# A change to a kernel

A Trainium2 kernel in raw Bass. Each change is traced through the code before it is run; then its result is given, and at the end why.

## The inputs

From the reference program:

~~~python
D_MODEL = 1024
BATCH = 1
SEQ = 1024
DEPTH = 1
DEC_BATCH = 8
DEC_SEQ = 1
PAST_LEN = 1024
PAGE_SIZE = 128
DA_HEADS = 4
DA_QK_DIM = 64
DA_V_DIM = 2 * DA_QK_DIM
FX_HEADS = 8
FX_DIM = 64
DA_Q_COLS = DA_HEADS * 2 * DA_QK_DIM
DA_K_COLS = DA_HEADS * 2 * DA_QK_DIM
DA_V_COLS = DA_HEADS * DA_V_DIM
FX_COLS = FX_HEADS * FX_DIM
D_IN = DA_Q_COLS + DA_K_COLS + DA_V_COLS + 3 * FX_COLS + FX_HEADS
MIX_WIDTH = DA_HEADS * DA_V_DIM + FX_HEADS * FX_DIM
D_FF = 2816
CONV_W = 3
ROPE_THETA = 10000.0
Q_BLOCK = 128
NORM_EPS = 1e-6
kernel_name = "hymba_diff_fox_convffn_step"
_drawn_inputs = setup_inputs
def setup_inputs(seed: int = 0) -> dict:
    key = jax.random.key(seed)
    ks = iter(jax.random.split(key, 40))
    f32 = jnp.float32
    nrm = lambda shape, s=1.0: jax.random.normal(next(ks), shape, f32) * s
    n_pages = PAST_LEN // PAGE_SIZE
    n_pool = (DEC_BATCH * n_pages * 5) // 4
    perm = jax.random.permutation(next(ks), n_pool)[:DEC_BATCH * n_pages]
    page_table = perm.reshape(DEC_BATCH, n_pages).astype(jnp.int32)
    return {
        "x_prompt": nrm((BATCH, SEQ, D_MODEL)),
        "x_sample": nrm((DEC_BATCH, DEC_SEQ, D_MODEL)),
        "cache_diff_k": nrm((DEPTH, n_pool, PAGE_SIZE, DA_HEADS, 2 * DA_QK_DIM)),
        "cache_diff_v": nrm((DEPTH, n_pool, PAGE_SIZE, DA_HEADS, DA_V_DIM)),
        "cache_fox_k": nrm((DEPTH, n_pool, PAGE_SIZE, FX_HEADS, FX_DIM)),
        "cache_fox_v": nrm((DEPTH, n_pool, PAGE_SIZE, FX_HEADS, FX_DIM)),
        "cache_fox_logf": jax.nn.log_sigmoid(3.0 + nrm((DEPTH, n_pool, PAGE_SIZE, FX_HEADS))),
        "state_ffn_conv": nrm((DEPTH, DEC_BATCH, CONV_W - 1, D_FF)),
        "page_table": page_table,
        "attn_pre_g": 1.0 + nrm((DEPTH, D_MODEL), 0.02),
        "w_in": nrm((DEPTH, D_MODEL, D_IN), D_MODEL ** -0.5),
        "b_f": 3.0 + nrm((DEPTH, FX_HEADS), 0.1),
        "lam_q1": nrm((DEPTH, DA_QK_DIM), 0.1),
        "lam_k1": nrm((DEPTH, DA_QK_DIM), 0.1),
        "lam_q2": nrm((DEPTH, DA_QK_DIM), 0.1),
        "lam_k2": nrm((DEPTH, DA_QK_DIM), 0.1),
        "subln_g": 1.0 + nrm((DEPTH, DA_V_DIM), 0.02),
        "w_o": nrm((DEPTH, MIX_WIDTH, D_MODEL), MIX_WIDTH ** -0.5),
        "attn_post_g": 1.0 + nrm((DEPTH, D_MODEL), 0.02),
        "ffn_pre_g": 1.0 + nrm((DEPTH, D_MODEL), 0.02),
        "w_gate": nrm((DEPTH, D_MODEL, D_FF), D_MODEL ** -0.5),
        "w_up": nrm((DEPTH, D_MODEL, D_FF), D_MODEL ** -0.5),
        "conv_w": nrm((DEPTH, CONV_W, D_FF), CONV_W ** -0.5),
        "conv_b": nrm((DEPTH, D_FF), 0.02),
        "w_down": nrm((DEPTH, D_FF, D_MODEL), D_FF ** -0.5),
        "ffn_post_g": 1.0 + nrm((DEPTH, D_MODEL), 0.02),
    }
def setup_inputs(seed=0):
    import zlib
    import numpy as np
    out = dict(_drawn_inputs(seed))
    spreads = {}
    factors = {'lam_q2': 8.0,
     'subln_g': 3.59,
     'attn_post_g': 3.51,
     'ffn_pre_g': 2.781,
     'conv_b': 5.025,
     'ffn_post_g': 16.997,
     'cache_fox_logf': 2.99}
    for name, (base, spread) in spreads.items():
        noise = np.random.default_rng([zlib.crc32(name.encode()), seed]).standard_normal(out[name].shape)
        drawn = base * np.exp(spread * noise) if base else spread * noise
        out[name] = __import__('jax').numpy.asarray(drawn.astype(out[name].dtype))
    for name, factor in factors.items():
        out[name] = (out[name] * factor).astype(out[name].dtype)
    return out
~~~

## The kernel

This version passes the check below. Parts that the changes do not touch are left out, as marked.

~~~python
import math
from contextlib import ExitStack
import numpy as np
import concourse.bass as bass
from concourse import mybir
F32 = mybir.dt.float32
F32R = mybir.dt.float32r
BF16 = mybir.dt.bfloat16
I32 = mybir.dt.int32
ALU = mybir.AluOpType
ACT = mybir.ActivationFunctionType
AX = mybir.AxisListType.X
P = 128
D = 1024
KC = D // P
SEQ = 1024
NT = SEQ // P
DB = 8
TOK = SEQ + DB
THIRD = TOK // 3
PAGES = 8
PAST = PAGES * P
NPOOL = DB * PAGES * 5 // 4
MAPS = 8
HD = 64
GRP = MAPS * HD
FF = 2816
FC = FF // P
EPS = 1e-6
LAM_INIT = 0.8 - 0.6 * math.exp(0.0)
SCALE = HD ** -0.5
NEG = -1e37
THETA = 10000.0
LO_ROW = 32
QA, KA, QF, KF, VA, VF = range(6)
BLOCK_COL = {QA: 0, KA: 512, VA: 1024, QF: 1536, KF: 2048, VF: 2560}
ORDER = [QA, QF, KA, KF, VA, VF]
F_COL = 3072
C_ID, C_MASK, C_SUFFIX, C_ONES, C_HM, C_SELB, C_SIGN, C_ROPE, C_SELH = (
    0, 128, 256, 384, 512, 1024, 1032, 1040, 1040 + 9 * P)
C_END = C_SELH + MAPS * P
# ... lines 42 to 61 left out
        at = C_ROPE + t * P
# ... lines 63 to 70 left out
    def __init__(self, nc, base):
        self.nc, self.base, self.n, self.made = nc, base, 0, {}
    def at(self, off, name, cols, dt=F32):
        assert off + (2 if dt == BF16 else 4) * cols <= 212800, (name, off + 4 * cols)
        key = (off, name, cols, dt)
        if key not in self.made:
            self.made[key] = self._make(off, name, cols, dt)
        return self.made[key]
    def _make(self, off, name, cols, dt):
        self.n += 1
        return self.nc.alloc_sbuf_tensor_at(f"{name}_{self.n}", [P, cols], dt, offset=self.base + off)
def view(tensor, **dims):
    names = list(dims)
    return tensor[:, :].rearrange("p (%s) -> p %s" % (" ".join(names), " ".join(names)),
                             **{n: dims[n] for n in names[:-1]})
HT_BYTES = 4 * KC * TOK
R_HI, R_LO = 0, HT_BYTES
R_ID = 2 * HT_BYTES + 512
R_SMALL = R_ID + 512
R_F = R_SMALL + 256
R_PT = R_F + 864
R_OS = R_SMALL + 1408
R_FREE = R_OS + 4 * D
R_LF = R_OS + 1024
R_OT = 4 * (12 * SEQ + 4 * SEQ)
R_WO = R_FREE + 4 * NT * D
R_ZS = R_FREE + 4 * (4 * KC * GRP + 6 * GRP + 6 * GRP + (NT + 1) * P + KC * P)
R_SCORES = R_ZS + 4 * (6 * GRP + 8 * GRP)
R_ROPE = R_ZS - 4 * (KC * P + (NT + 1) * P)
R_TMP = R_ROPE - 8 * GRP
def project(nc, io, place):
# ... lines 102 to 107 left out
    w_lo = view(place.at(o, "w_lo", 2 * KC * GRP, F32R), s=2, k=KC, n=GRP); o += 8 * KC * GRP
    RAW = 3
    raw = view(place.at(o, "w_raw", RAW * 2 * GRP), s=RAW, k=2, n=GRP); o += 4 * RAW * 2 * GRP
    zst = view(place.at(o, "z_stage", 2 * GRP), s=2, n=GRP); o += 8 * GRP
    zraw = view(place.at(o, "z_raw", 2 * GRP), s=2, n=GRP); o += 8 * GRP
    tmp = view(place.at(o, "rope_tmp", 2 * GRP), s=2, n=GRP); o += 8 * GRP
    rope = view(place.at(o, "rope", (NT + 1) * P), t=NT + 1, n=P); o += 4 * (NT + 1) * P
    hsp = view(place.at(o, "h_sample", KC * P, F32R), k=KC, m=P); o += 4 * KC * P
    assert o == R_ZS
    zs = view(place.at(o, "z_sample", 6 * GRP), g=6, n=GRP); o += 4 * 6 * GRP
    KP = 4
    kpage = view(place.at(o, "k_page", KP * 2 * GRP), s=KP, n=2 * GRP)
    XS = 2
    x_sb = view(place.at(o, "x", XS * D), s=XS, n=D)
    xn = view(place.at(o + 8 * D, "xn", 2 * D), s=2, n=D)
    g_bc = place.at(o + 24 * D, "g_bc", D); o += 4 * KP * 2 * GRP
    assert o == R_SCORES
    scores = place.at(o, "scores", DB * PAGES * 16); o += 4 * DB * PAGES * 16
    qbc = view(place.at(o, "q_bc", 2 * 2 * GRP), s=2, n=2 * GRP); o += 16 * GRP
    small = place.at(R_SMALL, "small", 64)
    ssq, ms, rstd, expo, b_f = (small[:, 9 * n:9 * n + 9] for n in range(5))
    b_f = b_f[:, 0:MAPS]
    f_sb = place.at(R_F, "f_tmp", 3 * (NT + 1) * MAPS)
    junk = scores
    ptab = io["pt_sb"]
    w_v = io["w_in"].rearrange("(k p) n -> p k n", p=P)
    sem = lambda n: io["ctx"].enter_context(nc.semaphore("a_" + n))
    consts_in, ssq_done, ms_done, rstd_done = map(sem, ["consts_in", "ssq_done", "ms_done", "rstd_done"])
    x_in = [sem(f"x_in{s}") for s in range(XS)]
    xn_done, tr_done, hi_done, lo_done = map(sem, ["xn_done", "tr_done", "hi_done", "lo_done"])
    raw_in = [sem(f"raw_in{s}") for s in range(RAW)]
    w_hi_done, w_lo_done, proj_done, evac, rope_step = map(sem, ["w_hi_done", "w_lo_done", "proj_done", "evac", "rope_step"])
    z_done, z_copy = map(sem, ["z_done", "z_copy"])
    stored = [sem("stored0"), sem("stored1")]
    zs_stored, qs_stored = map(sem, ["zs_stored", "qs_stored"])
    qbc_in = [sem("qbc_in0"), sem("qbc_in1")]
    kp_in = [sem(f"kp_in{s}") for s in range(KP)]
    mult_done, red_done, zeroed = map(sem, ["mult_done", "red_done", "zeroed"])
    lf_in = sem("lf_in")
    io["loads_through"] = [(s, 32 * (DB * PAGES // KP)) for s in kp_in] + [(s, 16 * (24 // RAW)) for s in raw_in]
    lf = view(place.at(R_LF, "lf_pages", DB * PAGES * MAPS), g=DB * PAGES, h=MAPS)
    f_prod, ft_done = map(sem, ["f_prod", "ft_done"])
    f_in, wf_done, f_done, f_step, f_stored = map(sem, ["f_in", "wf_done", "f_done", "f_step", "f_stored"])
    PS = io["PS"]
    wf_hi = w_hi[:, 1, 0, 0:KC * MAPS].rearrange("p (k n) -> p k n", n=MAPS)
    wf_lo = w_lo[:, 1, 0, 0:KC * MAPS].rearrange("p (k n) -> p k n", n=MAPS)
    ft = qbc[0:MAPS, :, :].rearrange("p s n -> p (s n)")[:, 0:TOK]
    wf_raw = tmp[:, 0, 0:KC * MAPS].rearrange("p (k n) -> p k n", n=MAPS)
    NS = NT + 1
    steps = [(i, t) for i in range(6) for t in range(NS)]
    is_rope = lambda i, t: ORDER[i] in (QA, KA)
    uses_zraw = lambda i, t: is_rope(i, t) or t == NT
    zr_count = [0]
# ... lines 161 to 165 left out
    pages_at = {}
    per = -(-DB * PAGES // ((6 - PG0) * NS))
    for n in range(DB * PAGES):
        pages_at.setdefault((PG0 + n // per // NS, n // per % NS), []).append(n)
    with nc.Block() as block:
        @block.sync
        def _(sp):
            def load_x(t):
                if t >= XS:
                    sp.wait_ge(xn_done, t - XS + 1)
                n = P if t < NT else DB
                src = io["x"][t * P:t * P + P, :] if t < NT else io["xs"]
                sp.dma_start(x_sb[0:n, t % XS, :], src).then_inc(x_in[t % XS], 16)
            load_x(0)
            sp.dma_start(g_bc[:, :], io["attn_pre_g"].to_broadcast([P, D])).then_inc(consts_in, 16)
            sp.dma_start(ident[:, :], io["consts"][:, C_ID:C_ID + P]).then_inc(consts_in, 16)
            load_x(1)
            sp.dma_start(wf_raw, w_v[:, :, F_COL:F_COL + MAPS]).then_inc(f_in, 16)
            sp.dma_start(b_f, io["b_f"].to_broadcast([P, MAPS])).then_inc(f_in, 16)
            sp.dma_start(ptab[0:1, :], io["page_table"]).then_inc(consts_in, 16)
            sp.dma_start(rope[:, :, :], io["consts"][:, C_ROPE:C_SELH].rearrange("p (t n) -> p t n", n=P)).then_inc(consts_in, 16)
            def load_w(q):
                i, pair = divmod(q, 4)
                if q >= RAW:
                    sp.wait_ge(w_lo_done, q - RAW + 1)
                c = BLOCK_COL[ORDER[i]]
                sp.dma_start(raw[:, q % RAW, :, :], w_v[:, 2 * pair:2 * pair + 2, c:c + GRP]).then_inc(raw_in[q % RAW], 16)
            for t in range(XS, NS):
                load_x(t)
                if t < XS + RAW:
                    load_w(t - XS)
            for q in range(RAW, 16):
                load_w(q)
            sp.wait_ge(z_done, zr_count[PG0 * NS])
            for n, g in enumerate((QA, QF)):
                sp.dma_start(io["qs_dram"][:, n * GRP:n * GRP + GRP], zs[0:DB, g, :]).then_inc(qs_stored, 16)
            sp.wait_ge(qs_stored, 32)
            def load_page(g):
                b, n = divmod(g, PAGES)
                if n == 0:
                    if b >= 2:
                        sp.wait_ge(mult_done, (b - 1) * PAGES)
                    sp.dma_start(qbc[:, b % 2, :], io["qs_dram"][b:b + 1, :].to_broadcast([P, 2 * GRP])).then_inc(qbc_in[b % 2], 16)
                if g >= KP:
                    sp.wait_ge(red_done, g - KP + 1)
                page = sp.value_load(ptab[0:1, g:g + 1], min_val=0, max_val=NPOOL - 1)
                for kind, cache in enumerate((io["c_dk"], io["c_fk"])):
                    sp.dma_start(kpage[:, g % KP, kind * GRP:(kind + 1) * GRP],
                                 cache[bass.ds(page * P, P), :]).then_inc(kp_in[g % KP], 16)
            sp.wait_ge(consts_in, 64)
            q = 16
            for i, t in steps[PG0 * NS:]:
                while q < 24 and ((q - RAW) // 4 - 1, (q - RAW) % 4) < (i, t):
                    load_w(q)
                    q += 1
                for g in pages_at.get((i, t), []):
# ... lines 222 to 226 left out
            load_value_page = value_pages(io, place)[-1]
            for g in range(VP_EARLY):
                load_value_page(sp, g)
            sp.wait_ge(lf_in, 16 * DB * PAGES)
# ... lines 231 to 233 left out
        def _(pool):
# ... lines 235 to 238 left out
            for t in range(NS):
                n = P if t < NT else DB
                pool.wait_ge(ssq_done, t + 1)
                pool.tensor_scalar(ms[0:n, t:t + 1], ssq[0:n, t:t + 1], 1.0 / D, EPS, ALU.mult, ALU.add).then_inc(ms_done, 1)
                pool.wait_ge(ms_done, t + 1)
                pool.tensor_tensor(rstd[0:n, t:t + 1], ms[0:n, t:t + 1], expo[0:n, t:t + 1], ALU.pow).then_inc(rstd_done, 1)
            pool.wait_ge(consts_in, 64)
            with pool.Fori(0, DB * PAGES) as g:
# ... lines 247 to 249 left out
                b = g // PAGES
                if g % PAGES == 0:
                    pool.wait_ge(qbc_in[b % 2], 16 * (b // 2 + 1))
                pool.wait_ge(kp_in[g % KP], 32 * (g // KP + 1))
                pool.tensor_tensor(kpage[:, g % KP, :], kpage[:, g % KP, :], qbc[:, b % 2, :], ALU.mult).then_inc(mult_done, 1)
        @block.scalar
        def _(act):
            def square(t):
                n = P if t < NT else DB
                act.wait_ge(x_in[t % XS], 16 * (t // XS + 1))
                if t:
                    act.wait_ge(ssq_done, t)
                act.activation(junk[0:n, :], x_sb[0:n, t % XS, :], ACT.Square, accum_out=ssq[0:n, t:t + 1]).then_inc(ssq_done, 1)
            def hi_part(t):
                n = P if t < NT else DB
                for half in range(2):
                    act.wait_ge(tr_done, 2 * t + half + 1)
                    src = PS[:, 4 + 2 * (t % 2) + half, 0:4 * n].rearrange("p (k n) -> p k n", n=n)
                    dst = (ht_hi[:, 4 * half:4 * half + 4, t * P:t * P + n] if t < NT else
                           hsp[:, 4 * half:4 * half + 4, 0:n])
                    if t == NT:
                        act.wait_ge(zeroed, 2)
                        act.activation(ht_hi[:, 4 * half:4 * half + 4, SEQ:], src, ACT.Copy).then_inc(hi_done, 1)
                    act.activation(dst, src, ACT.Copy).then_inc(hi_done, 1)
            def w_split(q):
                i, pair = divmod(q, 4)
                act.wait_ge(raw_in[q % RAW], 16 * (q // RAW + 1))
                if i >= 2:
                    act.wait_ge(proj_done, NS * (i - 1))
                if i == 1:
                    act.wait_ge(f_prod, 1)
                act.activation(w_hi[:, i % 2, 2 * pair:2 * pair + 2, :], raw[:, q % RAW, :, :], ACT.Copy).then_inc(w_hi_done, 1)
            square(0)
            square(1)
            act.wait_ge(f_in, 32)
            act.activation(wf_hi, wf_raw, ACT.Copy).then_inc(wf_done, 1)
            for t in range(2, NS):
                square(t)
                hi_part(t - 2)
                if 4 <= t < 4 + RAW:
                    w_split(t - 4)
            hi_part(NT - 1)
# ... lines 292 to 295 left out
            pending = None
            for j, (i, t) in enumerate(steps):
                blk = ORDER[i]
                act.wait_ge(proj_done, j + 1)
# ... lines 300 to 314 left out
                    def pending(i=i, t=t, j=j, slot=slot, blk=blk):
                        if is_rope(i, t):
                            act.wait_ge(z_done, zr_count[j + 1])
                        else:
                            act.wait_ge(evac, j + 1)
                        dst = (io["q_dram"][t * P:(t + 1) * P, (blk == QF) * GRP:(blk == QF) * GRP + GRP]
                               if blk in (QA, QF) else out_of[blk][t * P:(t + 1) * P, :])
                        act.dma_start(dst, zst[:, slot, :]).then_inc(stored[slot], 16)
                elif blk in outs_of:
                    def pending(i=i, blk=blk):
                        act.wait_ge(z_done, zr_count[(i + 1) * NS])
                        act.dma_start(outs_of[blk], zs[0:DB, blk, :]).then_inc(zs_stored, 16)
# ... lines 327 to 342 left out
        def _(dve):
# ... lines 344 to 350 left out
                    if t < NT:
                        hi, dst = ht_hi_f[:, sl, t * P:t * P + n], ht_lo[:, sl, t * P:t * P + n]
                    else:
                        hi, dst = hsp[:, sl, 0:n].bitcast(F32), hsp[:, sl, LO_ROW:LO_ROW + n]
                    if t == NT:
                        dve.tensor_tensor(ht_lo[:, sl, SEQ:], src, ht_hi_f[:, sl, SEQ:], ALU.subtract)
                    dve.tensor_tensor(dst, src, hi, ALU.subtract).then_inc(lo_done, 1)
            def norm(t):
                n = P if t < NT else DB
                dve.wait_ge(rstd_done, t + 1)
                if t >= 2:
                    dve.wait_ge(tr_done, 2 * t - 2)
                dve.scalar_tensor_tensor(xn[0:n, t % 2, :], x_sb[0:n, t % XS, :], rstd[0:n, t:t + 1], g_bc[0:n, :],
                                         ALU.mult, ALU.mult).then_inc(xn_done, 1)
            norm(0)
            norm(1)
            for t in range(2, NS):
                norm(t)
                lo_part(t - 2)
            lo_part(NT - 1)
            lo_part(NT)
            dve.wait_ge(wf_done, 1)
            dve.tensor_tensor(wf_lo, wf_raw, wf_hi.bitcast(F32), ALU.subtract).then_inc(wf_done, 1)
            def w_split(q):
                i, pair = divmod(q, 4)
                dve.wait_ge(w_hi_done, q + 1)
                sl = (slice(None), i % 2, slice(2 * pair, 2 * pair + 2), slice(None))
                dve.tensor_tensor(w_lo[sl], raw[:, q % RAW, :, :], w_hi[sl].bitcast(F32), ALU.subtract).then_inc(w_lo_done, 1)
            for q in range(4):
                w_split(q)
            rs = 0
            fs = 0
            for j, (i, t) in enumerate(steps):
                blk = ORDER[i]
                n = P if t < NT else DB
# ... lines 386 to 441 left out
        def _(pe):
            pe.wait_ge(consts_in, 64)
            for t in range(NS):
                n = P if t < NT else DB
                pe.wait_ge(xn_done, t + 1)
                for half in range(2):
                    if t >= 2:
                        pe.wait_ge(lo_done, 2 * (t - 2) + half + 1)
                    for k in range(4):
                        c = (4 * half + k) * P
                        ins = pe.transpose(PS[:, 4 + 2 * (t % 2) + half, k * n:k * n + n], xn[0:n, t % 2, c:c + P], ident[0:n, 0:n])
                    ins.then_inc(tr_done, 1)
            pe.wait_ge(lo_done, 2 * NS)
            pe.wait_ge(wf_done, 2)
            for i in range(3):
                for k in range(KC):
                    for n, (w, a) in enumerate(((wf_hi, ht_hi), (wf_lo, ht_hi), (wf_hi, ht_lo))):
                        ins = pe.matmul(PS[0:MAPS, 4 + i, 0:THIRD], w[:, k, :], a[:, k, i * THIRD:(i + 1) * THIRD],
                                        start=(k == 0 and n == 0), stop=(k == KC - 1 and n == 2))
            ins.then_inc(f_prod, 1)
            for j, (i, t) in enumerate(steps):
                if t == 0:
                    pe.wait_ge(w_lo_done, 4 * (i + 1))
# ... lines 465 to 469 left out
                for k in range(KC):
                    for n, (a, w) in enumerate(parts):
                        at = a[:, k, t * P:(t + 1) * P] if t < NT else a[:, k, :]
                        ins = pe.matmul(PS[:, j % 4, :], at, w[:, i % 2, k, :], start=(n == 0 and k == 0),
                                        stop=(n == len(parts) - 1 and k == KC - 1))
                ins.then_inc(proj_done, 1)
                if j == 1:
                    pe.wait_ge(ft_done, 1)
                    for u in range(NS):
                        n = P if u < NT else DB
                        ins = pe.transpose(PS[0:n, 7, u * MAPS:(u + 1) * MAPS], ft[:, u * P:u * P + n], ident[0:MAPS, 0:MAPS])
                    ins.then_inc(f_done, 1)
VP_PLACES = ([R_FREE + 8 * GRP * s for s in range(4)]
             + [R_FREE + 4 * (4 * KC * GRP) + 8 * GRP * s for s in range(3)]
             + [8 * GRP * s for s in range(4)] + [R_WO + 4 * (4 + s) * D for s in range(4)])
VP, VP_EARLY = len(VP_PLACES), 7
def value_pages(io, place):
    slots = [place.at(at, f"v_page{s}", 2 * GRP) for s, at in enumerate(VP_PLACES)]
    if "vp_in" not in io:
        io["vp_in"] = [(io["ctx"].enter_context(io["nc"].semaphore(f"d_vp_in{s}")), 0) for s in range(VP_EARLY + 1)] + io["loads_through"]
    vp_in = io["vp_in"]
    def slot(g):
        return slots[g % VP][:, :]
    def load(sp, g):
        page = sp.value_load(io["pt_sb"][0:1, g:g + 1], min_val=0, max_val=NPOOL - 1)
        for kind, cache in enumerate((io["c_dv"], io["c_fv"])):
            sp.dma_start(slot(g)[:, kind * GRP:(kind + 1) * GRP], cache[bass.ds(page * P, P), :]).then_inc(vp_in[g % VP][0], 16)
    return slot, vp_in, load
def decode_constants(io, place):
    consts = place.at(R_ROPE, "consts", C_ROPE - C_SUFFIX)
    lamv = view(place.at(R_TMP, "lam_vectors", 6 * HD), v=6, n=HD)
    if "d_consts_in" not in io:
        io["d_consts_in"] = io["ctx"].enter_context(io["nc"].semaphore("d_consts_in"))
    def load(sp):
        sp.dma_start(consts[:, :], io["consts"][:, C_SUFFIX:C_ROPE]).then_inc(io["d_consts_in"], 16)
        for n, name in enumerate(("lam_q1", "lam_k1", "lam_q2", "lam_k2")):
            sp.dma_start(lamv[:, n, :], io[name].to_broadcast([P, HD])).then_inc(io["d_consts_in"], 16)
    return consts, lamv, io["d_consts_in"], load
def attention_inputs(io, place):
# ... lines 509 to 516 left out
    if "b_load_in" not in io:
        io["b_load_in"] = [io["ctx"].enter_context(io["nc"].semaphore(f"b_{n}")) for n in ("load_in0", "load_in1", "consts_in")]
    *load_in, consts_in = io["b_load_in"]
    def load_constants(sp):
        sp.dma_start(craw, io["consts"][:, C_ID:C_ID + 2 * P]).then_inc(consts_in, 16)
        sp.dma_start(selraw, io["consts"][:, C_SELH:C_SELH + MAPS * P]).then_inc(consts_in, 16)
    def load_unit(sp, u, parts=(0, 1, 2)):
        q, c, kc = io["q_dram"], u * P, u % 4 * P
        k, v = (io["o_dk"], io["o_dv"]) if u < 4 else (io["o_fk"], io["o_fv"])
        k_q_v = ((qk[:, u % 2, 0, :, :], k, kc), (qk[:, u % 2, 1, :, :], q, c), (vr[:, u % 2, :, :], v, kc))
        for dst, src, at in [k_q_v[n] for n in parts]:
            sp.dma_start(dst, src[:, at:at + P].rearrange("(t p) c -> p t c", p=P)).then_inc(load_in[u % 2], 16)
    return qk, vr, probs, asum, craw, selraw, load_in, consts_in, load_constants, load_unit
def decode(nc, io, place):
# ... lines 531 to 537 left out
    small = place.at(R_SMALL, "small", 64)
    vpage, vp_in, load_value_page = value_pages(io, place)
    o = 4 * 4 * 2 * GRP
    epad = view(place.at(o, "e_pad", 2 * DB * PAGES * HD), k=2, g=DB * PAGES, c=HD); o += 8 * DB * PAGES * HD
# ... lines 542 to 557 left out
    PS = io["PS"]
    DOUT, FB, MT, MC, NM, LC, OD, OF = (PS[:, n, :] for n in (0, 1, 2, 3, 4, 5, 6, 7))
    mx, mxc, l_r, coef, lam = (cols[:, n:n + 1] for n in range(5))
    lsum = cols[:, 6:8]
    sem = lambda n: io["ctx"].enter_context(nc.semaphore("d_" + n))
# ... lines 563 to 567 left out
    with nc.Block() as block:
        @block.sync
        def _(sp):
            for g in range(VP_EARLY, DB * PAGES):
                if g >= VP:
                    sp.wait_ge(v_used, g - VP + 1)
                load_value_page(sp, g)
            load_constants, load_unit = attention_inputs(io, place)[-2:]
            load_constants(sp)
            for u in range(2):
                load_unit(sp, u, (0, 1))
            sp.wait_ge(v_used, DB * PAGES)
            for u in range(2):
                load_unit(sp, u, (2,))
        @block.gpsimd
        def _(pool):
            pool.memset(epad[:, :, :, :], 0.0).then_inc(zeroed, 1)
        @block.scalar
        def _(act):
            act.wait_ge(lam_step, 3)
            act.activation(lsum, lsum, ACT.Exp).then_inc(lam_step, 1)
            act.wait_ge(v_step, io["D_SUB"])
            act.activation(scores[:, :], scores[:, :], ACT.Exp).then_inc(e_done, 1)
            act.wait_ge(v_step, io["D_PN"])
            act.activation(npad[0:DB, :], npad[0:DB, :], ACT.Exp).then_inc(e_done, 1)
            act.wait_ge(zeroed, 1)
            act.wait_ge(e_done, 2)
            for b in range(DB):
                act.activation(epad[:, 1, b * PAGES:(b + 1) * PAGES, b * MAPS:(b + 1) * MAPS], sc5[:, 1, b, :, :], ACT.Copy).then_inc(padded, 1)
# ... lines 597 to 599 left out
            def step(ins):
                ins.then_inc(v_step, 1)
                count[0] += 1
                dve.wait_ge(v_step, count[0])
# ... lines 604 to 664 left out
        def _(pe):
# ... lines 666 to 683 left out
            pe.wait_ge(padded, 2 * DB)
            for k, g in enumerate((VA, VF)):
                pe.matmul(DOUT[k * HD:(k + 1) * HD, :], npad[0:DB, k * HD:(k + 1) * HD], zs[0:DB, g, :], start=True, stop=False,
                          skip_group_check=True)
            for g in range(DB * PAGES):
                loaded, before = vp_in[g % VP]
                pe.wait_ge(loaded, before + 32 * (g // VP + 1))
                for k in range(2):
                    ins = pe.matmul(DOUT[k * HD:(k + 1) * HD, :], epad[:, k, g, :], vpage(g)[:, k * GRP:(k + 1) * GRP],
# ... lines 693 to 698 left out
def output_weights(place):
    parts = (("wo_raw", R_WO, F32), ("wo_hi", R_WO + 4 * KC * D, F32R), ("wo_lo", R_WO, F32R))
    return [view(place.at(at, name, KC * D, dt), k=KC, n=D) for name, at, dt in parts]
def attend(nc, io, place):
# ... lines 703 to 729 left out
    PS = io["PS"]
    sem = lambda n: io["ctx"].enter_context(nc.semaphore("b_" + n))
# ... lines 732 to 735 left out
    NPREP = 4
    qk_done, max_step, max_done, exp_done, a_step, a_ready, pv_done, o_done = map(
        sem, ["qk_done", "max_step", "max_done", "exp_done", "a_step", "a_ready", "pv_done", "o_done"])
    UNITS = 8
    jobs = [(u, 2 * g + t, maps) for u in range(UNITS) for g in range(NT // 2)
            for maps in ([(0, 1)] if u < 4 else [(0,), (1,)]) for t in range(2)]
    NJ = len(jobs)
    first_job = [8 * u if u < 4 else 32 + 16 * (u - 4) for u in range(UNITS + 1)]
    maps_before = [0]
    for _, _, maps in jobs:
        maps_before.append(maps_before[-1] + len(maps))
    probs_slot = lambda J, k: 2 * (J % 2) + k if jobs[J][0] < 4 else J % 4
    blocks_of = lambda t: [(c, min(4, t + 1 - c)) for c in range(0, t + 1, 4)]
    def prep_at(J):
        u = jobs[J][0]
        n = J - first_job[u]
        every = (first_job[u + 1] - first_job[u]) // NPREP
        return None if u + 1 == UNITS or n % every else n // every
    t_end, p_end, nb = [0] * NJ, [NPREP] + [0] * (UNITS - 1), NPREP
    for J in range(NJ + 2):
# ... lines 756 to 758 left out
        if J >= 2:
            nb += len(blocks_of(jobs[J - 2][1]))
            t_end[J - 2] = nb
    s_bank, s_free = [], []
    at, last_in = 0, [0] * 4
    for J, (_, t, maps) in enumerate(jobs):
        for _ in maps:
            w = t // 4 + 1
            s_bank.append(at)
            s_free.append(max(last_in[at:at + w]))
            last_in[at:at + w] = [len(s_bank)] * w
            at = (at + w) % 4
    def s_psum(M, n):
        return PS[:, s_bank[M]:s_bank[M] + -(-n // 512), :].rearrange("p b c -> p (b c)")[:, 0:n]
    with nc.Block() as block:
        @block.sync
        def _(sp):
            for u in range(2, UNITS):
                sp.wait_ge(t_done, p_end[u - 2])
                sp.wait_ge(v_ready, u - 1)
                load_unit(sp, u)
            for s in (1, 0):
                if s == 0:
                    sp.wait_ge(t_done, p_end[UNITS - 1])
                sp.dma_start(wo_raw[:, 4 * s:4 * s + 4, :], io["w_o"].rearrange("(k p) n -> p k n", p=P)[:, 4 * s:4 * s + 4, :]).then_inc(wo_in, 16)
            sp.wait_ge(wo_in, 32)
# ... lines 785 to 803 left out
        def _(act):
# ... lines 805 to 825 left out
            def v_hi(u):
                act.wait_ge(load_in[u % 2], 16 * 3 * (u // 2 + 1))
                if u >= 2:
                    act.wait_ge(pv_done, first_job[u - 1] // 2)
                act.activation(vh[:, u % 2, :, :], vr[:, u % 2, :, :], ACT.Copy).then_inc(v_hi_done, 1)
            def evac(G):
                w = P if jobs[2 * G][0] < 4 else HD
                act.wait_ge(pv_done, G + 1)
                if G:
                    act.wait_ge(ot_done, G)
                act.activation(ot[0:w, :, :].rearrange("p q n -> p (q n)"), PS[0:w, 7, 0:2 * P], ACT.Copy).then_inc(pv_copy, 1)
# ... lines 837 to 839 left out
            for J in range(NJ + 3):
# ... lines 841 to 851 left out
                if J < NJ:
                    u, t, maps = jobs[J]
                    for m in maps:
                        M = maps_before[J] + (m if u < 4 else 0)
# ... lines 856 to 864 left out
                        act.activation(probs[:, probs_slot(J, k), 0:n], s_psum(M, n),
                                       ACT.Exp, bias=stat[:, J % 8, k:k + 1], scale=SCALE,
                                       accum_out=stat[:, J % 8, 2 + k:3 + k]).then_inc(exp_done, 1)
                    if J - first_job[u] == 4 and u + 1 < UNITS:
                        v_hi(u + 1)
# ... lines 870 to 872 left out
        def _(dve):
            b = 0
            steps = [0, 0, 0]
            def step(n, s, ins):
                ins.then_inc(s, 1)
                steps[n] += 1
                dve.wait_ge(s, steps[n])
# ... lines 880 to 886 left out
            def prep_lo(n, u):
                nonlocal b
                kind, half = divmod(n, 2)
                dve.wait_ge(t_hi, b + 1)
                cols = slice(half * 512, (half + 1) * 512)
                for m in range(2):
                    src = PS[m * HD:(m + 1) * HD, 4 + b % 3, :]
                    dst, high = ((ks[HD:, u % 2, m, cols], ks[0:HD, u % 2, m, cols]), (ql[0:HD, u % 2, m, cols], qh[0:HD, u % 2, m, cols]))[kind]
                    ins = dve.tensor_tensor(dst, src, high.bitcast(F32), ALU.subtract)
                ins.then_inc(t_lo, 1)
                b += 1
            for n in range(NPREP):
                prep_lo(n, 0)
            def rows_out(G):
                u, t, maps = jobs[2 * G]
                w = P if u < 4 else HD
                c = u * P + (0 if u < 4 else maps[0] * HD)
                dve.wait_ge(ot_done, G + 1)
                for half in range(2):
                    dve.tensor_scalar(o_all[:, t + half, c:c + w], PS[:, 7, (2 + half) * P:(2 + half) * P + w],
                                      stat[:, (2 * G + half) % 8, 4:5], None, ALU.mult).then_inc(o_done, 1)
            for J in range(NJ + 4):
# ... lines 909 to 919 left out
                if J < NJ:
                    u, t, maps = jobs[J]
                    n = (t + 1) * P
                    for m in maps:
                        M = maps_before[J] + (m if u < 4 else 0)
# ... lines 925 to 947 left out
        def _(pe):
# ... lines 949 to 953 left out
            def bank():
                if b >= 3:
                    pe.wait_ge(t_lo, b - 2)
                return PS[:, 4 + b % 3, :]
            def prep(n, u):
                nonlocal b
                kind, half = divmod(n, 2)
                if n == 0:
                    pe.wait_ge(load_in[u % 2], 16 * 3 * (u // 2 + 1))
                dst = bank()
                for c in range(4):
                    ins = pe.transpose(dst[:, c * P:(c + 1) * P], qk_rows[:, u % 2, kind, 4 * half + c, :], ident[:, :])
                ins.then_inc(t_done, 1)
                b += 1
            def qk(J):
# ... lines 969 to 972 left out
                for m in maps:
                    M = maps_before[J] + (m if u < 4 else 0)
# ... lines 975 to 1005 left out
            def pv(G):
# ... lines 1007 to 1015 left out
                for k in range(t + 2):
                    for n, (v, x) in enumerate(((vh, ath), (vh, atl), (vl, ath))):
                        ins = pe.matmul(PS[0:w, 7, 0:2 * P], v[:, u % 2, k, c:c + w], x[:, G % 2, k, :],
                                        start=(k == 0 and n == 0), stop=(k == t + 1 and n == 2))
                ins.then_inc(pv_done, 1)
            def turn_back(G):
                w = P if jobs[2 * G][0] < 4 else HD
                pe.wait_ge(pv_copy, G + 1)
                for half in range(2):
                    ins = pe.transpose(PS[:, 7, (2 + half) * P:(2 + half) * P + w], ot[0:w, half, :], ident[0:w, 0:w])
                ins.then_inc(ot_done, 1)
# ... lines 1027 to 1040 left out
WR = 3
GATE_BANKS, UP_BANKS = (2, 3, 4), (0, 1, 5)
def ffn_product(pe, PS, bank, w_hi, w_lo, ht_hi, ht_lo, slot, i):
    for k in range(KC):
        for n, (w, a) in enumerate(((w_hi, ht_hi), (w_hi, ht_lo), (w_lo, ht_hi))):
            ins = pe.matmul(PS[:, bank, 0:THIRD], w[:, slot, k, :], a[:, k, i * THIRD:(i + 1) * THIRD],
                            start=(k == 0 and n == 0), stop=(k == KC - 1 and n == 2))
    return ins
def ffn_weights(io, place):
# ... lines 1050 to 1054 left out
    if "gu" not in io:
        io["gu"] = [io["ctx"].enter_context(io["nc"].semaphore("e_" + n)) for n in ("raw_in0", "raw_in1", "gu_hi", "gu_lo")]
    *raw_in, gu_hi, gu_lo = io["gu"]
    def load(sp, q):
        w = io[("w_gate", "w_up")[q % 2]].rearrange("(k p) n -> p k n", p=P)
        sp.dma_start(raw[:, q % 2, :, :], w[:, :, q // 2 * P:(q // 2 + 1) * P]).then_inc(raw_in[q % 2], 16)
    def split_hi(act, q):
        act.wait_ge(raw_in[q % 2], 16 * (q // 2 + 1))
        act.activation(w_hi[:, q % WR, :, :], raw[:, q % 2, :, :], ACT.Copy).then_inc(gu_hi, 1)
    def split_lo(pool, q):
        pool.wait_ge(gu_hi, q + 1)
        pool.tensor_tensor(w_lo[:, q % WR, :, :], raw[:, q % 2, :, :], w_hi[:, q % WR, :, :].bitcast(F32), ALU.subtract).then_inc(gu_lo, 1)
    return w_hi, w_lo, gu_lo, load, split_hi, split_lo
def merge(nc, io, place):
# ... lines 1069 to 1078 left out
    h = place.at(o, "h", D); o += 4 * D
    junk = view(place.at(o, "squares", 2 * D), s=2, n=D); o += 8 * D
    g_post = place.at(o, "g_post", D); o += 4 * D
    g_pre = place.at(o, "g_pre", D); o += 4 * D
# ... lines 1083 to 1085 left out
    PS = io["PS"]
    sem = lambda n: io["ctx"].enter_context(nc.semaphore("c_" + n))
    sub_in, consts_in, consts_done, zeroed, w_hi_done, w_lo_done = map(sem, ["sub_in", "consts_in", "consts_done", "zeroed", "w_hi_done", "w_lo_done"])
    x_in = [sem("x_in0"), sem("x_in1")]
    x2_stored = [sem("x2_stored0"), sem("x2_stored1")]
    a_sq, a_rstd, a_norm, pool_step, t_done, t_hi, t_lo, b_done = map(
# ... lines 1092 to 1094 left out
    NS = NT + 1
# ... lines 1096 to 1107 left out
    A, Y, X = 0, 16, 20
    with nc.Block() as block:
        @block.sync
        def _(sp):
# ... lines 1112 to 1114 left out
            for t in range(NS + 1):
# ... lines 1116 to 1119 left out
                if t < NS:
                    if t >= 2:
                        sp.wait_ge(x2_done, t - 1)
                    src = io["x"][t * P:(t + 1) * P, :] if t < NT else io["xs"]
                    sp.dma_start(xr[0:rows(t), t % 2, :], src).then_inc(x_in[t % 2], 16)
                if t >= 1:
                    u = t - 1
# ... lines 1127 to 1131 left out
        def _(pool):
            n_step = 0
            def rstd(t, cs, width, done):
                nonlocal n_step
                n = rows(t)
                pool.tensor_scalar(st[0:n, 1, cs], st[0:n, 0, cs], 1.0 / width, EPS, ALU.mult, ALU.add).then_inc(pool_step, 1)
                n_step += 1
                pool.wait_ge(pool_step, n_step)
                pool.tensor_tensor(st[0:n, 2, cs], st[0:n, 1, cs], st[0:n, 3, cs], ALU.pow).then_inc(done, 1)
            pool.memset(st[:, 3, :], -0.5).then_inc(zeroed, 1)
            pool.wait_ge(zeroed, 1)
            def a_stat(v):
                pool.wait_ge(a_sq, 4 * v + 4)
                rstd(v, slice(A + 4 * (v % 4), A + 4 * (v % 4) + 4), P, a_rstd)
            for v in range(3):
                a_stat(v)
            for u in range(NS):
                pool.wait_ge(y_sq, u + 1)
                rstd(u, slice(Y + u % 2, Y + u % 2 + 1), D, y_rstd)
                if u + 3 < NS:
                    a_stat(u + 3)
                pool.wait_ge(x2_sq, u + 1)
                rstd(u, slice(X + u % 2, X + u % 2 + 1), D, x2_rstd)
                if NT - 2 <= u < NT:
                    split_ffn_lo(pool, u - (NT - 2))
        @block.scalar
        def _(act):
            b = 0
            def hi(t):
                nonlocal b
                n = rows(t)
                for half in range(2):
                    act.wait_ge(t_done, b + 1)
                    src = PS[:, 4 + b % 4, 0:4 * n].rearrange("p (k n) -> p k n", n=n)
                    act.activation(ht_hi[:, 4 * half:4 * half + 4, t * P:t * P + n], src, ACT.Copy).then_inc(t_hi, 1)
                    b += 1
            def a_squares(v):
                n = rows(v)
                for k in range(4):
                    c = A + 4 * (v % 4) + k
                    if v >= 4 and k == 0:
                        act.wait_ge(a_norm, 4 * (v - 3))
                    if v or k:
                        act.wait_ge(a_sq, 4 * v + k)
                    act.activation(junk[0:n, 1, 0:P], attn(v)[:, k * P:(k + 1) * P], ACT.Square, accum_out=st[0:n, 0, c:c + 1]).then_inc(a_sq, 1)
            for v in range(2):
                a_squares(v)
# ... lines 1179 to 1183 left out
            for t in range(NS + 1):
                u = t - 1
                if u >= 0:
# ... lines 1187 to 1190 left out
                    if u >= 2:
                        act.wait_ge(y_scaled, u - 1)
                    act.activation(junk[0:n, 0, :], y_of(u), ACT.Square, accum_out=st[0:n, 0, Y + u % 2:Y + u % 2 + 1]).then_inc(y_sq, 1)
                if t + 1 < NS:
                    hi(t + 1)
                if u >= 0:
# ... lines 1197 to 1200 left out
                    if u >= 2:
                        act.wait_ge(h_done, u - 1)
                    act.activation(junk[0:n, 0, :], x2[0:n, u % 2, :], ACT.Square, accum_out=st[0:n, 0, X + u % 2:X + u % 2 + 1]).then_inc(x2_sq, 1)
                    hi(u)
                    if NT - 2 <= u < NT:
                        split_ffn_hi(act, u - (NT - 2))
        @block.vector
        def _(dve):
            b = 0
            def lo(t):
                nonlocal b
                n = rows(t)
                for half in range(2):
                    dve.wait_ge(t_hi, b + 1)
                    src = PS[:, 4 + b % 4, 0:4 * n].rearrange("p (k n) -> p k n", n=n)
                    sl = (slice(None), slice(4 * half, 4 * half + 4), slice(t * P, t * P + n))
                    dve.tensor_tensor(ht_lo[sl], src, ht_hi[sl].bitcast(F32), ALU.subtract).then_inc(t_lo, 1)
                    b += 1
            def norm_attn(v):
                n = rows(v)
                dve.wait_ge(a_rstd, v + 1)
                for k in range(4):
                    c = A + 4 * (v % 4) + k
                    head = attn(v)[:, k * P:(k + 1) * P]
                    dve.scalar_tensor_tensor(head, head, st[0:n, 2, c:c + 1], g_sub[0:n, :], ALU.mult, ALU.mult).then_inc(a_norm, 1)
# ... lines 1226 to 1236 left out
            for t in range(NS + 1):
# ... lines 1238 to 1242 left out
                if u >= 0:
# ... lines 1244 to 1250 left out
                    dve.wait_ge(y_scaled, u + 1)
                    dve.wait_ge(x_in[u % 2], 16 * (u // 2 + 1))
                    dve.tensor_tensor(row, row, xr[0:m, u % 2, :], ALU.add).then_inc(x2_done, 1)
                    dve.wait_ge(x2_done, u + 1)
# ... lines 1255 to 1260 left out
        def _(pe):
            b = 0
            def turn(t, src):
                nonlocal b
                n = rows(t)
                for half in range(2):
                    if b >= 4:
                        pe.wait_ge(t_lo, b - 3)
                    for k in range(4):
                        c = (4 * half + k) * P
                        ins = pe.transpose(PS[:, 4 + b % 4, k * n:k * n + n], src[:, c:c + P], ident[0:n, 0:n])
                    ins.then_inc(t_done, 1)
                    b += 1
            for t in range(-1, NS + 1):
# ... lines 1275 to 1277 left out
                if 0 <= t < NS:
# ... lines 1279 to 1281 left out
                    for half in range(2):
                        for k in range(KC):
                            if t == 0 and half == 0:
                                pe.wait_ge(w_lo_done, k + 1)
                            for n, (a, w) in enumerate(((ht_hi, w_hi), (ht_hi, w_lo), (ht_lo, w_hi))):
                                ins = pe.matmul(PS[0:rows(t), 2 * (t % 2) + half, :], a[:, k, t * P:t * P + rows(t)],
                                                w[:, k, half * 512:half * 512 + 512],
# ... lines 1289 to 1299 left out
def ffn(nc, io, place):
# ... lines 1301 to 1312 left out
    GW = TOK + 8
    gb = view(place.at(o, "gate", 2 * GW), s=2, t=GW); o += 8 * GW
    cbuf = view(place.at(o, "conv", 2 * TOK), s=2, t=TOK); o += 8 * TOK
    NR = 2 * DB + 4
# ... lines 1317 to 1325 left out
    OS = 4
# ... lines 1327 to 1331 left out
    PS = io["PS"]
    sem = lambda n: io["ctx"].enter_context(nc.semaphore("e_" + n))
# ... lines 1334 to 1337 left out
    def wd_parts(g):
        return (wd_hi, wd_lo) if g < NG - 1 else (wd_last_hi, wd_last_lo)
# ... lines 1340 to 1346 left out
    NG = FC // 2
    NS = NT + 1
    PER = 3 * KC
# ... lines 1350 to 1352 left out
    EARLY = sum(third_of(t) < 2 for t in range(NS))
    FIRST = sum(third_of(t) < 1 for t in range(NS))
    def out_ready(engine, t):
        if t < EARLY:
            engine.wait_ge(out_early, t + 1)
        else:
            engine.wait_ge(out_late, t - EARLY + 1)
    def down_halves(f):
        return [] if f < 2 else [2 * (f - 2), 2 * (f - 2) + 1]
    with nc.Block() as block:
# ... lines 1363 to 1368 left out
            def load_unit(q):
                sp.wait_ge(gu_lo, q - 1)
                load_weights(sp, q)
            def load_down(q):
                if q >= 2:
                    sp.wait_ge(wdl, q - 1)
                sp.dma_start(wd_raw[:, q % 2, :], io["w_down"][q // 2 * P:(q // 2 + 1) * P, q % 2 * 512:q % 2 * 512 + 512]).then_inc(wd_in[q % 2], 16)
# ... lines 1376 to 1431 left out
        def _(act):
            def hi_unit(q):
                if q >= WR:
                    r = q - WR
                    act.wait_ge((gate_done, up_done)[r % 2], r // 2 + 1)
                split_hi(act, q)
# ... lines 1438 to 1475 left out
            for t in range(NS):
                n = rows(t)
                act.wait_ge(t_done, t + 1)
                if t:
                    act.wait_ge(y_sq, t)
                act.activation(sq[0:n, :], y_of(t), ACT.Square, accum_out=stat[0:n, 0, t:t + 1]).then_inc(y_sq, 1)
        @block.vector
        def _(dve):
            def norm(t):
                n = rows(t)
                dve.wait_ge(y_rstd, t + 1)
                if t >= OS:
                    dve.wait_ge(stored[t % OS], 16 * (t // OS))
                dve.scalar_tensor_tensor(out[0:n, t % OS, :], y_of(t), stat[0:n, 2, t:t + 1], g_post[0:n, :], ALU.mult, ALU.mult).then_inc(n_done, 1)
                if t >= EARLY:
                    dve.wait_ge(n_done, t + 1)
                    dve.wait_ge(x2_in[t % OS], 16 * (t // OS + 1))
                    dve.tensor_tensor(out[0:n, t % OS, :], out[0:n, t % OS, :], xr[0:n, t % OS, :], ALU.add).then_inc(out_late, 1)
# ... lines 1494 to 1535 left out
            def unit(q):
                f, up = divmod(q, 2)
                s = q % WR
                pe.wait_ge(gu_lo, q + 1)
                for i in range(3):
                    if f:
                        pe.wait_ge((g_evac, mul_done)[up], 3 * (f - 1) + i + 1)
                    if q == 0 and i < 2:
                        continue
                    ins = ffn_product(pe, PS, (GATE_BANKS, UP_BANKS)[up][i], w_hi, w_lo, ht_hi, ht_lo, s, i)
                ins.then_inc((gate_done, up_done)[up], 1)
# ... lines 1547 to 1602 left out
_SHAPES = {
# ... lines 1604 to 1611 left out
_OUTS = [("y", (1, SEQ, D)), ("ys", (DB, 1, D)), ("o_dk", (1, 1, SEQ, 4, P)), ("o_dv", (1, 1, SEQ, 4, P)),
# ... lines 1613 to 1616 left out
_FLAT = {"y": (SEQ, D), "ys": (DB, D), "o_dk": (SEQ, GRP), "o_dv": (SEQ, GRP), "o_fk": (SEQ, GRP),
         "o_fv": (SEQ, GRP), "o_flf": (SEQ, MAPS), "o_conv": (2, FF), "o_sdk": (DB, GRP), "o_sdv": (DB, GRP),
         "o_sfk": (DB, GRP), "o_sfv": (DB, GRP), "o_sflf": (DB, MAPS), "o_sconv": (DB, 2, FF)}
_ALIAS = {"x": "x_prompt", "xs": "x_sample", "c_dk": "cache_diff_k", "c_dv": "cache_diff_v",
          "c_fk": "cache_fox_k", "c_fv": "cache_fox_v", "c_lf": "cache_fox_logf"}
def build(nc, io):
    with ExitStack() as ctx:
        io["ctx"], io["nc"] = ctx, nc
        place = Place(nc, 16544)
        io["PS"] = ctx.enter_context(nc.psum_tensor("PS", [P, 8, 512], F32))
        io["pt_sb"] = nc.alloc_sbuf_tensor_at("pt_sb", [1, DB * PAGES], I32, offset=place.base + R_PT)
        io["q_dram"] = nc.dram_tensor("q_dram", (SEQ, 2 * GRP), F32).ap()
        io["qs_dram"] = nc.dram_tensor("qs_dram", (DB, 2 * GRP), F32).ap()
        io["x2_dram"] = nc.dram_tensor("x2_dram", (TOK, D), F32).ap()
        io.update(D_PADS=6, D_M1=12, D_DIAG=15, D_SUB=18, D_PN=20, D_L=24, D_GATED=28)
        for phase in PHASES:
            phase(nc, io, place)
PHASES = [project, decode, attend, merge, ffn]
def kernel(**inputs):
# ... lines 1636 to 1638 left out
    arrays, io = {}, {}
    for name, shape in _SHAPES.items():
        a = np.ascontiguousarray(inputs[name]).reshape(shape)
        arrays[f"in_{name}"] = a
        io[name] = nc.dram_tensor(f"in_{name}", a.shape, mybir.dt.from_np(a.dtype), kind="ExternalInput").ap()
    consts = shape_constants()
    arrays["in_consts"] = consts
    io["consts"] = nc.dram_tensor("in_consts", consts.shape, F32, kind="ExternalInput").ap()
    for short, name in _ALIAS.items():
        io[short] = io[name]
    for name, _ in _OUTS:
        io[name] = nc.dram_tensor(f"out_{name}", _FLAT[name], F32, kind="ExternalOutput").ap()
# ... lines 1651 to 1654 left out
~~~

## The check

Each version is built for the chip and then run in the instruction-level simulator with its race detector on. The run must end, and the outputs must be finite and agree with the reference within bounds. A version can fail by a data race, a semaphore race, a deadlock, NaN or inf, wrong values, a read of memory that it has not written, or a refusal by the build. The simulator fills memory that was never written with NaN and refuses most reads of bytes that still belong to an earlier tile. The race detector takes semaphore waits and drains, with what follows from them, as order. Queue order serves between TensorE's matmuls and transposes, except in the row-tile case below; on another engine it does not order a compute instruction's write after an earlier compute instruction's read, whatever the distance. It also counts as data races, when nothing orders them, two engines on one PSUM bank and 32-partition quadrant, reads included; two matmuls from different row tiles of one tiling mode into one bank and quadrant; and two Pool instructions in which different Q7 cores both read or both write the same 16 partitions, the cores being counted from each operand's start partition. A wait on an engine's compute instruction covers its earlier compute instructions. Most reads of SBUF or PSUM bytes last written under another tensor's name are refused, padding included.

## Change 1, to the kernel above

~~~diff
--- before.py
+++ after.py
@@ -117,8 +117,8 @@
     zs = view(place.at(o, "z_sample", 6 * GRP), g=6, n=GRP); o += 4 * 6 * GRP
     KP = 4
     kpage = view(place.at(o, "k_page", KP * 2 * GRP), s=KP, n=2 * GRP)
-    XS = 2
-    x_sb = view(place.at(o, "x", XS * D), s=XS, n=D)
+    x_sb = [place.at(at, f"x{n}", D) for n, at in enumerate((o, o + 4 * D, R_TMP - 16 * GRP, R_TMP - 8 * GRP))]
+    XS = len(x_sb)
     xn = view(place.at(o + 8 * D, "xn", 2 * D), s=2, n=D)
     g_bc = place.at(o + 24 * D, "g_bc", D); o += 4 * KP * 2 * GRP
     assert o == R_SCORES
@@ -145,6 +145,7 @@
     mult_done, red_done, zeroed = map(sem, ["mult_done", "red_done", "zeroed"])
     lf_in = sem("lf_in")
     io["loads_through"] = [(s, 32 * (DB * PAGES // KP)) for s in kp_in] + [(s, 16 * (24 // RAW)) for s in raw_in]
+    io["loads_through"] += [(x_in[n], 16 * len(range(n, NT + 1, XS))) for n in range(XS)]
     lf = view(place.at(R_LF, "lf_pages", DB * PAGES * MAPS), g=DB * PAGES, h=MAPS)
     f_prod, ft_done = map(sem, ["f_prod", "ft_done"])
     f_in, wf_done, f_done, f_step, f_stored = map(sem, ["f_in", "wf_done", "f_done", "f_step", "f_stored"])
@@ -175,11 +176,13 @@
                     sp.wait_ge(xn_done, t - XS + 1)
                 n = P if t < NT else DB
                 src = io["x"][t * P:t * P + P, :] if t < NT else io["xs"]
-                sp.dma_start(x_sb[0:n, t % XS, :], src).then_inc(x_in[t % XS], 16)
+                sp.dma_start(x_sb[t % XS][0:n, :], src).then_inc(x_in[t % XS], 16)
             load_x(0)
             sp.dma_start(g_bc[:, :], io["attn_pre_g"].to_broadcast([P, D])).then_inc(consts_in, 16)
             sp.dma_start(ident[:, :], io["consts"][:, C_ID:C_ID + P]).then_inc(consts_in, 16)
             load_x(1)
+            load_x(2)
+            load_x(3)
             sp.dma_start(wf_raw, w_v[:, :, F_COL:F_COL + MAPS]).then_inc(f_in, 16)
             sp.dma_start(b_f, io["b_f"].to_broadcast([P, MAPS])).then_inc(f_in, 16)
             sp.dma_start(ptab[0:1, :], io["page_table"]).then_inc(consts_in, 16)
@@ -192,8 +195,8 @@
                 sp.dma_start(raw[:, q % RAW, :, :], w_v[:, 2 * pair:2 * pair + 2, c:c + GRP]).then_inc(raw_in[q % RAW], 16)
             for t in range(XS, NS):
                 load_x(t)
-                if t < XS + RAW:
-                    load_w(t - XS)
+                if t >= NS - RAW:
+                    load_w(t - (NS - RAW))
             for q in range(RAW, 16):
                 load_w(q)
             sp.wait_ge(z_done, zr_count[PG0 * NS])
@@ -259,7 +262,7 @@
                 act.wait_ge(x_in[t % XS], 16 * (t // XS + 1))
                 if t:
                     act.wait_ge(ssq_done, t)
-                act.activation(junk[0:n, :], x_sb[0:n, t % XS, :], ACT.Square, accum_out=ssq[0:n, t:t + 1]).then_inc(ssq_done, 1)
+                act.activation(junk[0:n, :], x_sb[t % XS][0:n, :], ACT.Square, accum_out=ssq[0:n, t:t + 1]).then_inc(ssq_done, 1)
             def hi_part(t):
                 n = P if t < NT else DB
                 for half in range(2):
@@ -360,7 +363,7 @@
                 dve.wait_ge(rstd_done, t + 1)
                 if t >= 2:
                     dve.wait_ge(tr_done, 2 * t - 2)
-                dve.scalar_tensor_tensor(xn[0:n, t % 2, :], x_sb[0:n, t % XS, :], rstd[0:n, t:t + 1], g_bc[0:n, :],
+                dve.scalar_tensor_tensor(xn[0:n, t % 2, :], x_sb[t % XS][0:n, :], rstd[0:n, t:t + 1], g_bc[0:n, :],
                                          ALU.mult, ALU.mult).then_inc(xn_done, 1)
             norm(0)
             norm(1)
@@ -486,7 +489,7 @@
 def value_pages(io, place):
     slots = [place.at(at, f"v_page{s}", 2 * GRP) for s, at in enumerate(VP_PLACES)]
     if "vp_in" not in io:
-        io["vp_in"] = [(io["ctx"].enter_context(io["nc"].semaphore(f"d_vp_in{s}")), 0) for s in range(VP_EARLY + 1)] + io["loads_through"]
+        io["vp_in"] = [(io["ctx"].enter_context(io["nc"].semaphore(f"d_vp_in{s}")), 0) for s in range(VP - len(io["loads_through"]))] + io["loads_through"]
     vp_in = io["vp_in"]
     def slot(g):
         return slots[g % VP][:, :]
~~~

### Trace

1. Hunks in order.
- `x_sb` becomes four separate tensors `x0`..`x3` at `o`, `o + 4 * D`, `R_TMP - 16 * GRP` and `R_TMP - 8 * GRP`; `XS` goes from 2 to 4.
- `loads_through` gains four `(x_in[n], ...)` entries.
- `load_x` writes `x_sb[t % XS]`; `load_x(2)` and `load_x(3)` are added ahead of `wf_raw`.
- The first three `load_w` calls move to t = 6, 7, 8.
- `square` and `norm` read the new tensors.
- In `value_pages` the number of fresh semaphores goes from `VP_EARLY + 1` to `VP - len(io["loads_through"])`.

2. Addresses. HT_BYTES = 33024, R_FREE = 72576, R_ZS = 171392, R_ROPE = 162688, R_TMP = 158592. Back from `assert o == R_ZS`: `h_sample` 167296, `rope` 162688, `rope_tmp` 158592, `z_raw` 154496..158592, `z_stage` 150400..154496, `w_raw` 138112..150400. At `zs` end, o = 183680. So x0 is 183680..187776, x1 is 187776..191872, x2 is 150400..154496 (exactly `z_stage`), x3 is 154496..158592 (exactly `z_raw`). `xn` starts at 191872, so x1 does not touch it. The top of memory is unchanged.

3. Can x2 or x3 meet a write to `z_stage` or `z_raw` too early? Those hold projection results, evacuated after `act.wait_ge(proj_done, j + 1)`. The first projection comes after `pe.wait_ge(lo_done, 2 * NS)`. The last `lo_done` comes from `lo_part(NT)`, behind norm(0)..norm(8) on VectorE, and a wait on an instruction covers the engine's earlier ones. Each norm waits `rstd_done`, which follows `ssq_done`, so the ScalarE squares are covered too. The bytes are rewritten under their own names before their reads as results, so no stale name remains on the printed path. The exact evacuation writes are in left-out lines.

4. Slot reuse of x. Load 4 waits `xn_done >= 1`, which is norm(0), reader of slot 0, and square(0) precedes it through `rstd_done`. Load 6 waits 3 and load 8 waits 5. Readers wait `16 * (t // XS + 1)`: t = 0 gives 16, t = 5 gives 32 on slot 1, t = 8 gives 48 on slot 0. Two loads on one `x_in` are never in flight together, since the later needs the norm that used the earlier. VectorE has no wait on `x_in` itself, but `rstd_done` carries it. `xn` stays two deep under `tr_done`.

5. Does moving `load_w` deadlock? ScalarE reaches `w_split(0)` at t = 4, after square(4) and hi_part(2). `load_w(0)` stands after load_x(6), needing `xn_done` 3, i.e. norm(2): square(2) and `tr_done` 2, both earlier. `load_w(1)` stands after load_x(7), needing norm(3): square(3) at t = 3. `load_w(2)` stands after load_x(8), needing norm(4): square(4) comes before `w_split(0)` on ScalarE, and lo_part(1) needs hi_part(1), at t = 3. Nothing turns back on itself. load_w(3) waits `w_lo_done` 1, as its slot requires.

6. `loads_through` totals. `len(range(n, 9, 4))` is 3, 2, 2, 2, so 48, 32, 32, 32. These match the loads made. `kp_in` has 32 * 16 = 512 each; `raw_in` 16 * 8 = 128 each.

7. The table in `value_pages`. VP = 4 + 3 + 4 + 4 = 15. Before: 8 fresh + 4 `kp_in` + 3 `raw_in` = 15. After: `loads_through` has 4 + 3 + 4 = 11, so 15 - 11 = 4 fresh. Indices 0..3 are fresh, 4..7 are `kp_in[0..3]`, 8..10 `raw_in`, 11..14 `x_in`. The length is right and the thresholds in decode, `before + 32 * (g // VP + 1)`, add up: page 4 needs 544 on `kp_in[0]`.

8. But which pages load while `project` still runs? `for g in range(VP_EARLY): load_value_page(sp, g)` with VP_EARLY = 7 loads pages 0..6. Formerly all seven used fresh semaphores. Now pages 4, 5, 6 increment `kp_in[0]`, `kp_in[1]`, `kp_in[2]` by 32 each inside this block. Are the key-page waits on those semaphores finished by then?

9. The users: Pool runs g = 0..63 with `pool.wait_ge(kp_in[g % KP], 32 * (g // KP + 1))`. For g = 60 that is `kp_in[0] >= 512`, g = 61 `kp_in[1] >= 512`, g = 62 `kp_in[2] >= 512`. The SP queue issues key page 63 after `sp.wait_ge(red_done, 60)`, which covers pages 0..59 only. Pages 60, 61, 62 may then be in flight, with 480 settled on each semaphore. Value page 4 can add up to 32 to `kp_in[0]` before key page 60 has landed, and meet the wait for 512.

10. Does something order them? Sharing the SP queue does not: the Trainium skill (DMA: Bandwidth & Descriptors) says completion is not FIFO per issuing engine, and that two DMAs in flight sharing one semaphore can let a wait pass before the first landed. Lines 222 to 226 are left out; they stand between the page loop and the early loads, and must hold whatever protects `w_hi` slot 0 and `w_raw`, where the early pages land. The protection those bytes need is on the projections and weight splits, neither of which by itself means Pool has multiplied key page 60. A wait for `mult_done` or `red_done` past 62 cannot be excluded from the printed text. The printed `sp.wait_ge(lf_in, ...)` comes after the early loads and does not help.

11. Reuse of the others: `kp_in[3]`, `raw_in` and `x_in` serve value pages 7..14, loaded in `decode`, after the block ends. Those are closed by the block boundary.

12. Weighing. Placement, slot waits and the new load order hold. The one exposed place is indices 4..6 of `vp_in`: increments from early value pages onto `kp_in[0..2]` with Pool's waits for 512 apparently still open. The expected failure is a semaphore race at key pages 60..62; stale key data would only be its consequence. A pass would need a hidden wait in lines 222 to 226 covering the last multiplications.

Verdict before the run: it fails with a semaphore race (chance of passing: 14 in 100).

### Result

The version failed with a semaphore race.

~~~text
SemaphoreRace: SP (I-1417) increments semaphore 128:a_kp_in0 from 512 to 528 and is not ordered after Pool (I-1661)'s wait for it >= 512, which can be met by SP (I-1253) (incremented it to 496), SP (I-1254) (incremented it to 512) and also by SP (I-1254) (incremented it to 512) and this update: on hardware the wait may pass after either.
~~~

## Trying a fix

Steps 8 and 9 found this. I-1253 and I-1254 are key page 60's two halves, 480 to 512 on a_kp_in0; I-1417, 512 to 528, is value page 4's first. Entries 4..6 need semaphores whose waits are closed: x_in, put ahead of kp_in.

~~~diff
--- before.py
+++ after.py
@@ -146,5 +146,5 @@
     lf_in = sem("lf_in")
     io["loads_through"] = [(s, 32 * (DB * PAGES // KP)) for s in kp_in] + [(s, 16 * (24 // RAW)) for s in raw_in]
-    io["loads_through"] += [(x_in[n], 16 * len(range(n, NT + 1, XS))) for n in range(XS)]
+    io["loads_through"] = [(x_in[n], 16 * len(range(n, NT + 1, XS))) for n in range(XS)] + io["loads_through"]
     lf = view(place.at(R_LF, "lf_pages", DB * PAGES * MAPS), g=DB * PAGES, h=MAPS)
     f_prod, ft_done = map(sem, ["f_prod", "ft_done"])
~~~

Early pages 4 to 6 now use x_in[0..2], starting from 48, 32 and 32. SP's wait on z_done follows the projections, hence norm(8) and square(8), the last x_in reader. Entries 8 to 14 become kp_in and raw_in again, loaded only in decode; page 7 on x_in[3] is too. The length stays 15 and each total travels with its semaphore. The remaining risk is a later fault, in decode or in hidden lines, that this race masked. Chance of passing: 90 in 100.

The patched version passed the check.

The pass bears out the new order of `vp_in`, in the simulator only: the patched version was not run on a chip. It is a cure, gives up nothing of the change and adds no wait; no other printed place needs mending. The forecast's order through `z_done` rests on left-out writers; printed lines give it too, as `load_w(3)` waits for `w_lo_done`, which `w_split(0)` on VectorE raises after `norm(8)`.

## Why change 1 failed

The rule comes from the message and how waits are counted: an increment that a `>=` wait does not count is safe when it is ordered after that wait or after the increments that the wait counted; between DMA increments, as here, one ordered after neither races. Before the change `VP_EARLY + 1` fresh semaphores served every early value page.

The chip is exposed too. The Trainium skill (DMA: Bandwidth & Descriptors) says DMAs in flight sharing one semaphore can let a wait pass before the earlier data has landed, so Pool could multiply a stale key page.

The trace in hindsight. The verdict before the run was right. Steps 7 to 9 decided it, and they hold. Step 10 left open a hidden wait in the left-out lines; the result shows that none orders the increment on `a_kp_in0` after Pool's wait. The same race on `kp_in[1]` and `kp_in[2]` is likely, but the message does not name them. The pass of the patched version bears out in the simulator the placement and load order of steps 2 to 5, since its only difference from the failing version is the list order. Step 3 rested partly on left-out evacuation lines. Step 12 was stricter than the rule in tying a pass to a wait that covers the last multiplications, and so was the fix's text in asking for closed waits: a wait on SP for the landing of key pages 60 to 62, before value pages 4 to 6, would also have ordered the increments.

To carry over. When a change shrinks a pool of fresh semaphores and fills the slots with reused ones, map each index to its semaphore and check that every user issued before the block ends gets one whose earlier waits, or the increments they count, are already ordered before it. A right length and right totals do not show this.
